# A change to a kernel

A Trainium2 kernel in raw Bass. Each change is traced through the code before it is run; then its result is given, and at the end why.

## The inputs

From the reference program:

~~~python
D_MODEL = 2048
BATCH = 1
SEQ = 256
DEPTH = 1
DEC_BATCH = 8
DEC_SEQ = 1
PAST_LEN = 2048
PAGE_SIZE = 128
D_MIX = D_MODEL
D_CONF = D_MIX // 2
D_LRU = D_MIX - D_CONF
N_CONF_GROUPS = 8
N_LRU_HEADS = 8
LRU_HEAD_DIM = D_LRU // N_LRU_HEADS
CONF_KERNEL = 31
LRU_CONV = 4
LRU_C = 8.0
N_GROUPS = 4
EXPERTS_PER_GROUP = 8
N_EXPERTS = N_GROUPS * EXPERTS_PER_GROUP
TOP_K = 2
D_EXPERT = D_MODEL // 4
D_PLE = 256
EPS = 1e-6
D_IN = 2 * D_CONF + 2 * D_LRU
kernel_name = "hybrid_conformer_rglru_hmoe_step"
~~~

The reference program's inputs, by name, type and shape:

~~~text
x_prompt: float32 [1, 256, 2048]
x_sample: float32 [8, 1, 2048]
state_conf_conv: float32 [1, 8, 30, 1024]
state_lru_conv: float32 [1, 8, 3, 1024]
state_lru_h: float32 [1, 8, 1024]
p_prompt: float32 [1, 1, 256, 256]
p_sample: float32 [1, 8, 1, 256]
norm1_g: float32 [1, 2048]
w_in: float32 [1, 2048, 4096]
b_in: float32 [1, 4096]
conf_dw_w: float32 [1, 31, 1024]
conf_dw_b: float32 [1, 1024]
conf_ln_g: float32 [1, 1024]
conf_ln_b: float32 [1, 1024]
lru_conv_w: float32 [1, 4, 1024]
lru_conv_b: float32 [1, 1024]
lru_wa: float32 [1, 8, 128, 128]
lru_ba: float32 [1, 8, 128]
lru_wx: float32 [1, 8, 128, 128]
lru_bx: float32 [1, 8, 128]
lru_lambda: float32 [1, 1024]
w_out: float32 [1, 2048, 2048]
norm2_g: float32 [1, 2048]
w_grp: float32 [1, 2048, 4]
b_grp: float32 [1, 4]
w_rt: float32 [1, 2048, 32]
b_rt: float32 [1, 32]
w_gate: float32 [1, 32, 2048, 512]
w_up: float32 [1, 32, 2048, 512]
w_down: float32 [1, 32, 512, 2048]
ple_norm_g: float32 [1, 2048]
w_ple: float32 [1, 256, 2048]
w_pg: float32 [1, 2048, 2048]
b_pg: float32 [1, 2048]
final_g: float32 [2048]
~~~

## The kernel

This version passes the check below. Parts that the changes do not touch are left out, as marked.

~~~python
import numpy as np
import concourse.bass as bass
from concourse import mybir
from concourse.alu_op_type import AluOpType as ALU
ACT = mybir.ActivationFunctionType
F32 = mybir.dt.float32
I32 = mybir.dt.int32
U32 = mybir.dt.uint32
AX = mybir.AxisListType.X
D = 2048
SEQ = 256
NB = 8
TOK = SEQ + NB
# ... lines 14 to 16 left out
E = 32
NG = 4
EG = E // NG
F = D // 4
DP = 256
EPS = 1e-6
P = 128
KD = D // P
TC = DC // P
ROWS = [P, P, NB]
NS = 12
CH_IN = 32
CH_OUT = 16
CH_PLE = 2
CH_FRONT = CH_IN + CH_OUT + CH_PLE
CH_EXP = 12
CH_PG0 = CH_FRONT + E * CH_EXP
WIN = 64
# ... lines 35 to 40 stand in the diff
V_N1, V_PN, V_BIN, V_BPG, V_DWB, V_LNG, V_LNB = 248, 264, 280, 312, 328, 336, 344
V_LW, V_LB, V_BA, V_BX, V_LAM, V_H0 = 352, 384, 392, 400, 408, 416
NV = 480
GROUP_COL = [0, 256, 512, 768, 2048, 2560, 3072, 3584]
UW = CK - 1 + TOK
LW = LK - 1 + TOK
CT_IN, CT_OUT, CT_PLE, CT_PG = 0, 32, 48, 64
def build(nc, a, o):
    top = [((nc.sbuf_base + 31) // 32) * 32]
    def region(size):
        at = top[0]
        top[0] += size
        assert top[0] <= nc.sbuf_usable_end, (top[0], nc.sbuf_usable_end)
        return at
    def place(name, shape, dt, at):
        return nc.alloc_sbuf_tensor_at(name, shape, dt, offset=at)
    def sem(name):
# ... lines 58 to 64 stand in the diff
    ring = place("ring", [P, NS, D], F32, r_ring)
    h = place("h", [P, 3, D], F32, r_h)
    U = place("U", [P, TC, UW], F32, r_big)
    at = r_big + TC * UW * 4
    mix = place("mix", [P, KD, TOK], F32, at)
    stage = place("stage", [P, 2, DC], F32, at)
    lstage = place("lstage", [P, DC], F32, at + 8192)
    vrow = place("vrow", [P, 5, P], F32, at + 12288)
    ptmp = place("ptmp", [P, 240], F32, at + 14848)
    at += KD * TOK * 4
    L = place("L", [P, TC, LW], F32, at)
    at += TC * LW * 4
    wr = place("wr", [P, KD, NG + E], F32, at)
    at += KD * (NG + E) * 4
    br = place("br", [P, NG + E], F32, at)
# ... lines 80 to 88 stand in the diff
    xdump = place("xdump", [P, 2, D], F32, r_xs)
    sdump = place("sdump", [P, 512], F32, r_xs + 12288)
    dg = place("dg", [P, 3, P], F32, r_xs + 16896)
    g1 = place("g1", [P, 3, D], F32, r_xs + 16896)
    lxc = place("lxc", [P, TC, TOK], F32, r_xs)
    wa = place("wa", [P, TC, P], F32, r_xs + 8448)
    wx = place("wx", [P, TC, P], F32, r_xs + 8448 + 4096)
    R = place("R", [P, 4, TOK], F32, r_xs + 16640)
    I = place("I", [P, 2, TOK], F32, r_xs + 20864)
    sc_out = place("sc_out", [P, DC], F32, r_xs)
    sl_out = place("sl_out", [P, DC], F32, r_xs + 4096)
    sh_out = place("sh_out", [P, DC], F32, r_xs + 8192)
# ... lines 101 to 115 stand in the diff
    vT = place("vT", [P, NV], F32, at + 1024)
    T = place("T", [P, 4, TOK], F32, at + 2944)
    pconv = place("pconv", [P, TC, NB], F32, at + 2944)
    sqp = place("sqp", [P, 3, 4], F32, r_const + 10560)
    g2n = place("g2n", [P, KD], F32, r_const + 10496)
    zeros = place("zeros", [P, 512], F32, at + 3200)
    sq = place("sq", [P, 2, TOK], F32, at + 7168)
    plru = place("plru", [P, TC, NB], F32, at + 7168)
    sg = place("sg", [P, TOK], F32, at + 9280)
    g2 = place("g2", [P, KD], F32, at + 10336)
    negc = place("negc", [P, TC], F32, at + 10400)
    ssum = place("ssum", [P, 4], F32, at + 10432)
    rstd = place("rstd", [P, 4], F32, at + 10464)
# ... lines 129 to 131 left out
    ra = at + 2944
    rsz = [0]
    def rt(name, shape, dt=F32):
        n = 4
        for s in shape[1:]:
            n *= s
        x = place(name, shape, dt, ra + rsz[0])
        rsz[0] += (n + 31) // 32 * 32
        assert rsz[0] <= 7392
# ... lines 141 to 146 stand in the diff
    gmx = rt("gmx", [P, 3, 8])
    gix = rt("gix", [P, 3, 8], U32)
    gf = rt("gf", [P, 3])
    gex = rt("gex", [P, 3, NG])
    gw = rt("gw", [P, 3])
    oh4 = rt("oh4", [P, 3, NG])
    el = rt("el", [P, 3, NG, EG])
    ein = rt("ein", [P, 3, EG])
# ... lines 155 to 161 left out
    cnt = rt("cnt", [P, E])
# ... lines 163 to 175 left out
    otabi = rt("otabi", [P, 2], I32)
    ps = nc.alloc_psum_tensor("ps", [P, 8, 512], F32)
    y_dram = nc.dram_tensor("y_sorted", (YROWS, D), F32, kind="Internal").ap()
    ov_dram = nc.dram_tensor("over_table", (MAX_OVER, 2), I32, kind="Internal").ap()
# ... lines 180 to 189 left out
    iotas_ready = sem("iotas_ready")
# ... lines 191 to 203 left out
    acc_full = sem("acc_full")
# ... lines 205 to 237 left out
    rx_ready = sem("rx_ready")
    logits_full = sem("logits_full")
    softmax_in = sem("softmax_in")
    softmax_out = sem("softmax_out")
    assigned = sem("assigned")
    ranks_full = sem("ranks_full")
    table_ready = sem("table_ready")
# ... lines 245 to 258 stand in the diff
    over_out = sem("over_out")
    over_free = sem("over_free")
    rows_back = [sem(f"rows_back{c}") for c in range(3)]
    h2_ready = sem("h2_ready")
    pg_ready = sem("pg_ready")
    prod_ready = sem("prod_ready")
    y_ready = sem("y_ready")
# ... lines 266 to 269 left out
    def chunk_view(n):
# ... lines 271 to 281 left out
        if n < CH_FRONT:
            v = a["w_ple"].rearrange("l (k p) c -> p (l k) c", p=P)
            return v[:, n - CH_FRONT + 2:n - CH_FRONT + 3, :], D
# ... lines 285 to 289 left out
    def used(n):
        if n < CH_IN + CH_OUT:
            if n % 4 == 3:
                return acc_full, n + 1
            return chunk_used, 3 * (n // 4) + n % 4 + 1
        if n < CH_FRONT:
            return acc_full, CT_PG
        m = n - CH_PG0
        if m % 4 == 3:
            return acc_full, CT_PG + m + 1
        return chunk_used, 3 * (CH_IN + CH_OUT) // 4 + 6 * E + 3 * (m // 4) + m % 4 + 1
    def used_expert(e, j):
        if j in (6, 7):
            return main["products"], e + 1
        if j == CH_EXP - 1:
            return main["down"], e + 1
# ... lines 306 to 315 left out
    def down_view(e, t):
        return a["w_down"].rearrange("l e (t p) d -> t p (l e) d", p=P)[t, :, bass.ds(e, 1), :]
    def expert_view(e, j):
        if j < 8:
            return (gate_v, up_v)[j % 2][:, bass.ds(e, 1), j // 2 * D:(j // 2 + 1) * D]
        return down_view(e, j - 8)
    @block.sync
    def _(sp):
        def load(n):
# ... lines 325 to 329 left out
            if w == 256:
                dst = ring[:, slot(n), :].rearrange("p (k h c) -> p k h c", c=w, h=2)
                for half in range(2):
                    sp.dma_start(dst[:, :, half, :], src[half]).then_inc(slot_loaded[slot(n)], 16)
# ... lines 334 to 337 left out
        sp.dma_start(h[0:NB, 2, :], a["x_sample"][:, 0, :]).then_inc(x_loaded[2], 16)
        sp.dma_start(h[:, 0, :], a["x_prompt"][0, 0:P, :]).then_inc(x_loaded[0], 16)
        for n, (dst, src) in enumerate(row_loads(a, vrow, stage, lstage, g2)):
# ... lines 341 to 350 left out
        with sp.Fori(1, E) as e:
# ... lines 352 to 356 left out
        n_over = sp.value_load(offs[0:1, 40:41], min_val=0, max_val=MAX_OVER)
        with sp.If(n_over > 0):
            sp.wait_ge(main["down"], E)
            with sp.Fori(0, n_over) as i:
                e = sp.value_load(ov_dram[bass.ds(i, 1), 0:1], min_val=0, max_val=E - 1)
# ... lines 362 to 374 left out
    def _(pool):
        pool.memset(ident[:, :], 0.0).then_inc(consts_ready, 1)
        pool.memset(ones[:, :], 1.0).then_inc(consts_ready, 1)
        pool.memset(U[:, :, 0:CK - 1], 0.0).then_inc(consts_ready, 1)
        pool.memset(L[:, :, 0:LK - 1], 0.0).then_inc(consts_ready, 1)
        pool.memset(zeros[:, :], 0.0).then_inc(zeros_ready, 1)
        pool.wait_ge(consts_ready, 4)
        pool.affine_select(out=ident[:, :], in_=ident[:, :], compare_op=ALU.not_equal, fill=1.0,
                           base=0, pattern=[[-1, P]], channel_multiplier=1).then_inc(consts_ready, 1)
        pool.dma_start(o["conf_sample"][0, :, 0:CK - 2, :], a["state_conf_conv"][0, :, 1:CK - 1, :])\
            .then_inc(state_out, 16)
        pool.dma_start(o["lru_sample"][0, :, 0:LK - 2, :], a["state_lru_conv"][0, :, 1:LK - 1, :])\
# ... lines 387 to 395 stand in the diff
        pool.wait_ge(tail_taken, 2)
        pool.dma_start(o["lru_prompt"][0, 0, :, :], sl_out[0:LK - 1, :]).then_inc(state_out, 16)
        pool.dma_start(o["lru_sample"][0, :, LK - 2, :], sl_out[LK - 1:LK - 1 + NB, :]).then_inc(state_out, 16)
        pool.wait_ge(tail_taken, 3)
        pool.dma_start(o["h_prompt"][0, :, :], sh_out[0:1, :]).then_inc(state_out, 16)
        pool.dma_start(o["h_sample"][0, :, :], sh_out[1:1 + NB, :]).then_inc(state_out, 16)
        pool.memset(tri[:, :], 1.0).then_inc(iotas_ready, 1)
        pool.wait_ge(iotas_ready, 1)
        pool.affine_select(out=tri[:, :], in_=tri[:, :], compare_op=ALU.is_gt, fill=0.0, base=0,
                           pattern=[[1, P]], channel_multiplier=-1).then_inc(iotas_ready, 1)
        pool.iota(i32r[:, :], [[1, E]], base=0, channel_multiplier=0,
                  allow_small_or_imprecise_dtypes=True).then_inc(iotas_ready, 1)
        pool.iota(win64[:, :], [[WIN, 4]], base=WIN, channel_multiplier=0,
                  allow_small_or_imprecise_dtypes=True).then_inc(iotas_ready, 1)
# ... lines 410 to 441 stand in the diff
                pool.indirect_dma_start(g[0:r, c, :], None, y_dram[:, :],
                                        bass.IndirectOffsetOnAxis(ap=rowix[0:r, q, c:c + 1], axis=0))\
                    .then_inc(rows_back[c], 16)
        pool.wait_ge(state_out, 16 * 8)
    @block.tensor
    def _(pe):
        def turn(out, src, r):
            if r == P:
                return pe.transpose(out, src, ident[:, :])
            return pe.matmul(out, src, ident[:, :], start=True, stop=True)
        def dense(n, chunk0, rhs, kt, wait_k=None):
            if CT_OUT <= n - 3 < CT_PLE:
# ... lines 454 to 456 left out
            for k in range(kt):
                if kt == KD:
                    ch, kk = chunk0 + k // 4, k % 4
                    w = ring[:, slot(ch), kk * 512 + (n % 4) * P:kk * 512 + (n % 4) * P + P]
                    first, done = n % 4 == 0 and kk == 0, n % 4 == 3 and kk == 3
                else:
                    ch = chunk0 + k
                    w = ring[:, slot(ch), (n - CT_PLE) * P:(n - CT_PLE + 1) * P]
                    first, done = n == CT_PLE, False
                if first:
# ... lines 467 to 469 left out
                mm = pe.matmul(ps[:, n % 3, 0:TOK], w, rhs[:, k, :], start=(k == 0), stop=(k == kt - 1))
                if done and k < kt - 1:
                    mm.then_inc(chunk_used, 1)
            mm.then_inc(acc_full, 1)
# ... lines 474 to 477 left out
        for b in range(5):
            w = widths[b]
            last = pe.transpose(ps[:, 7, c0:c0 + w], vrow[0:w, b, :], ident[0:w, 0:w])
            c0 += w
        last.then_inc(vec_turned, 1)
        def turn_states(first):
            if first == 0:
                pe.wait_ge(late_rows, 32)
            for j in range(first, first + 4):
# ... lines 487 to 489 left out
                pe.transpose(ps[:, b, 0:120], stage[0:120, 0, j * P:(j + 1) * P], ident[0:120, 0:120])
                pe.transpose(ps[:, b, 120:240], stage[0:120, 1, j * P:(j + 1) * P], ident[0:120, 0:120])\
                    .then_inc(state_turned, 1)
        def turn_lru_states():
            pe.wait_ge(vec_ready, 1)
            for j in range(TC):
                last = pe.transpose(ps[:, 7, j * 24:(j + 1) * 24], lstage[0:24, j * P:(j + 1) * P], ident[0:24, 0:24])
            last.then_inc(state_turned, 1)
        def turn_x(base, src, ready):
            pe.wait_ge(dg_ready, ready)
            for k in range(KD):
                if k >= 4:
                    if k % 2 == 0:
                        pe.wait_ge(xT_dve, base + k // 2 - 1)
                    else:
                        pe.wait_ge(xT_act, base + k // 2 - 1)
# ... lines 506 to 518 left out
        def mean():
            pe.wait_ge(conv_done, TC)
            for j in range(TC):
                mm = pe.matmul(ps[:, 6, 0:TOK], ones[:, :], mix[:, j, :], start=(j == 0), stop=(j == TC - 1))
            mm.then_inc(mean_full, 1)
        def var(p):
            pe.wait_ge(sq_ready, 2 * p + 2)
            for j in range(2 * p, 2 * p + 2):
                mm = pe.matmul(ps[:, 7, 0:TOK], ones[:, :], sq[:, j % 2, :], start=(j == 0), stop=(j == TC - 1))
            mm.then_inc(sq_used, 1)
# ... lines 529 to 560 left out
        def turn_tails(which):
# ... lines 562 to 564 left out
            for j in range(TC):
                src, r = [(U[:, j, SEQ:UW], CK - 1 + NB), (L[:, j, SEQ:LW], LK - 1 + NB), (htail[:, j, :], 1 + NB)][which]
                last = turn(ps[0:r, 5 + j // 4, (j % 4) * P:(j % 4 + 1) * P], src, r)
            last.then_inc(tail_turned, 1)
        def turn_router(m):
# ... lines 570 to 574 left out
            for c in range(3):
                r = ROWS[c]
                last = pe.transpose(ps[:, 6, c * P:c * P + r], h[0:r, c, m * P:(m + 1) * P], ident[0:r, 0:r])
            last.then_inc(r_turned, 1)
        def logits(m):
# ... lines 580 to 582 left out
            for c in range(3):
                r = ROWS[c]
                mm = pe.matmul(ps[0:r, 7, c * 64:c * 64 + NG + E], rxT[:, m % 3, c * P:c * P + r], wr[:, m, :],
                               start=(m == 0 and c == 0), stop=(m == KD - 1), skip_group_check=True)
            if m == KD - 1:
                mm.then_inc(logits_full, 1)
        for n in range(CT_OUT, CT_PLE):
# ... lines 590 to 599 left out
            if m in (8, 9):
# ... lines 601 to 606 left out
                for c in range(3):
                    r = ROWS[c]
                    last = pe.transpose(ps[:, 5, c * P:c * P + r], prow[0:r, c, k * P:(k + 1) * P], ident[0:r, 0:r])
                last.then_inc(p_turned, 1)
        turn_back(KD - 1, 0)
        logits(KD - 3)
        turn_router(KD - 2)
        logits(KD - 2)
# ... lines 615 to 621 stand in the diff
        for c in range(3):
            r = ROWS[c]
            for cc in range(c + 1):
                rr = ROWS[cc]
                pe.matmul(ps[0:r, 6, c * 64:c * 64 + E], ones[0:rr, 0:r] if cc < c else tri[0:r, 0:r],
                          asg[0:rr, cc, :], start=(cc == 0), stop=(cc == c))
        for c in range(3):
# ... lines 629 to 650 stand in the diff
                loaded(2 * j + 1)
                for kk in range(4):
                    k = 4 * j + kk
                    for part in range(2):
                        mm = pe.matmul(ps[part * WIN:(part + 1) * WIN, 0, :], xwin[:, k, :],
                                       ring[:, slots[2 * j + part], kk * F:(kk + 1) * F],
                                       start=(k == 0), stop=(k == KD - 1))
# ... lines 658 to 663 stand in the diff
                               ident[WIN:2 * WIN, WIN:2 * WIN], start=True, stop=True)
            mm.then_inc(sems["turned"], 1)
            pe.wait_ge(sems["hid"], i + 1)
            for t in range(4):
                loaded(8 + t)
                for b in range(2):
                    for half in range(2):
                        q = 2 * half + b
                        mm = pe.matmul(ps[half * WIN:(half + 1) * WIN, 2 + b, :], hid[:, t, :],
# ... lines 673 to 688 stand in the diff
                expert(i, extra, list(range(CH_EXP)), over_wait, False)
        turn_x(8, lambda c, k: h[0:ROWS[c], c, k * P:(k + 1) * P], 6)
        def wait_xT3(k):
            if k % 2 == 0:
                pe.wait_ge(xT_dve, 8 + k // 2 + 1)
            else:
                pe.wait_ge(xT_act, 8 + k // 2 + 1)
        def turn_prod(m):
# ... lines 697 to 703 left out
        for n in range(CT_PG, CT_PG + KD):
            dense(n, CH_PG0 + 4 * ((n - CT_PG) // 4), xT, KD, wait_xT3 if n == CT_PG else None)
            if n > CT_PG:
                turn_prod(n - CT_PG - 1)
        turn_prod(KD - 1)
    @block.scalar
    def _(act):
# ... lines 711 to 714 left out
        def link(ins):
            step(ins)
            act.wait_ge(act_order, order[0])
# ... lines 718 to 734 left out
        link(act.activation(spt[:, 0, :], spt[:, 0, :], ACT.Exp, scale=-1.0))
        step(act.activation(spt[:, 1, :], spt[:, 0, :], ACT.Ln, bias=ones[:, 0:1]))
        def take_xT(base, gain):
            for k in range(1, KD, 2):
                act.wait_ge(x_turned, 2 * base + k + 1)
                act.activation(xT[:, k, :], ps[:, 3 + k % 4, 0:TOK], ACT.Copy, scale=gain(k)).then_inc(xT_act, 1)
# ... lines 741 to 748 left out
        def quarter_squares(q, base, dump):
            act.wait_ge(h_added, base + 4 * q + 4)
# ... lines 751 to 758 left out
            if j >= 2:
                act.wait_ge(i_used, j - 1)
            act.activation(I[:, j % 2, :], ps[:, 4, 0:TOK], ACT.Sigmoid, bias=vT[:, V_BX + j:V_BX + j + 1])\
                .then_inc(gates_taken, 1)
        def decays(b):
            act.wait_ge(gates_taken, 4 * b + 4)
            act.wait_ge(vec_ready, 2)
            if b:
                act.wait_ge(scan_done, 1)
            else:
                act.wait_ge(y_out, 32)
            for j in range(4):
                act.activation(T[:, j, :], R[:, j, :], ACT.Tanh, scale=negc[:, 4 * b + j:4 * b + j + 1])
            for j in range(4):
                last = act.activation(R[:, j, :], R[:, j, :], ACT.Exp, scale=negc[:, 4 * b + j:4 * b + j + 1])
            last.then_inc(tanh_ready, 1)
            act.wait_ge(z_ready, b + 1)
            act.activation(T[:, :, :], T[:, :, :], ACT.Sqrt, scale=-1.0).then_inc(beta_ready, 1)
        for n in range(CT_OUT):
            g, i = n // 4, n % 4
            col = V_BIN + GROUP_COL[g] // P + (i if g >= 4 else i % 2 + i // 2 * TC)
            bias = vT[:, col:col + 1]
            bank = ps[:, n % 3, 0:TOK]
            act.wait_ge(acc_full, n + 1)
# ... lines 783 to 812 left out
        for j in range(TC):
            act.wait_ge(scaled, j + 1)
            act.activation(mix[:, j, :], mix[:, j, :], ACT.Silu, scale=vT[:, V_LNG + j:V_LNG + j + 1],
                           bias=vT[:, V_LNB + j:V_LNB + j + 1]).then_inc(mixc_ready, 1)
        def take_router(m):
            act.wait_ge(r_turned, m + 1)
            act.activation(rxT[:, m % 3, :], ps[:, 6, 0:TOK], ACT.Copy, scale=g2n[:, m:m + 1]).then_inc(rx_ready, 1)
        for m in range(KD):
            n = CT_OUT + m
            act.wait_ge(acc_full, n + 1)
            if m >= 2:
                act.wait_ge(h_turned, m - 1)
            act.activation(hT[:, m % 2, :], ps[:, n % 3, 0:TOK], ACT.Copy).then_inc(hT_ready, 1)
# ... lines 826 to 829 left out
            if m in (9, 10):
                act.wait_ge(p_turned, m - 8)
                act.activation(pT[:, m - 9, :], ps[:, 5, 0:TOK], ACT.Copy).then_inc(pT_ready, 1)
        take_router(KD - 2)
        take_router(KD - 1)
        quarter_squares(3, 0, sdump)
        act.wait_ge(ms_ready, 2)
        act.activation(ssum[:, 0:3], ssum[:, 0:3], ACT.Sqrt).then_inc(root_ready, 1)
# ... lines 838 to 844 stand in the diff
            act.wait_ge(acc_full, n + 1)
            act.activation(pleT[:, m, :], ps[:, n % 3, 0:TOK], ACT.Copy).then_inc(acc_free, 1)
        for c in range(3):
# ... lines 848 to 875 stand in the diff
            act.wait_ge(h2_ready, n + 1)
            squares(g0[0:r, c, :], h[0:r, c, :], ssum[0:r, c:c + 1])
        act.wait_ge(ms_ready, 3)
        act.activation(ssum[:, 0:3], ssum[:, 0:3], ACT.Sqrt).then_inc(root_ready, 1)
        act.dma_start(fing[:, :], a["final_g"].partition_broadcast(P)).then_inc(fing_loaded, 16)
        take_xT(8, lambda k: vT[:, V_PN + k:V_PN + k + 1])
        for m in range(KD):
            n = CT_PG + m
            act.wait_ge(acc_full, n + 1)
# ... lines 885 to 894 left out
        act.activation(hg[:, 1, :], hg[:, 1, :], ACT.Copy, scale=rstd[:, 1:2]).then_inc(y_act, 1)
# ... lines 896 to 898 left out
    def _(dve):
# ... lines 900 to 904 left out
        def link(ins):
            dve.wait_ge(dve_order, step(ins))
        def stt(out, in0, s, in1, op0, op1):
            return dve.scalar_tensor_tensor(out=out, in0=in0, scalar=s, in1=in1, op0=op0, op1=op1)
        def inverse_rms(n):
            dve.tensor_scalar(ssum[:, 0:3], ssum[:, 0:3], 1.0 / D, EPS, ALU.mult, ALU.add).then_inc(ms_ready, 1)
            dve.wait_ge(root_ready, n)
            return dve.reciprocal(rstd[:, 0:3], ssum[:, 0:3])
        def diagonals():
            for c in range(3):
                r = ROWS[c]
                dve.tensor_scalar(dg[0:r, c, 0:r], ident[0:r, 0:r], rstd[0:r, c:c + 1], None, ALU.mult)\
# ... lines 917 to 929 left out
        def take_xT(base, gain):
            for k in range(0, KD, 2):
                dve.wait_ge(x_turned, 2 * base + k + 1)
# ... lines 933 to 948 left out
        for j in range(TC):
            dve.wait_ge(state_turned, j + 1)
            link(dve.tensor_tensor(ptmp[:, :].rearrange("p (b t) -> p b t", b=NB),
                                   ps[:, 3 + j % 4, 0:240].rearrange("p (b t) -> p b t", b=NB),
                                   cw[:, j:j + 1, :].broadcast_to([P, NB, CK - 1]), ALU.mult))
            dve.tensor_reduce(pconv[:, j, :], ptmp[:, :].rearrange("p (b t) -> p b t", b=NB), AX, ALU.add)\
                .then_inc(state_used, 1)
            dve.wait_ge(state_used, j + 1)
        link(dve.tensor_tensor(pconv[:, :, :], pconv[:, :, :],
                               vT[:, V_DWB:V_DWB + TC].unsqueeze(2).broadcast_to([P, TC, NB]), ALU.add))
        dve.wait_ge(state_turned, TC + 1)
        lw = vT[:, V_LW:V_LW + TC * (LK - 1)].rearrange("p (t c) -> p c t", c=TC)
        for j in range(TC):
            link(dve.tensor_tensor(ptmp[:, 0:24].rearrange("p (b t) -> p b t", b=NB),
                                   ps[:, 7, j * 24:(j + 1) * 24].rearrange("p (b t) -> p b t", b=NB),
                                   lw[:, j:j + 1, :].broadcast_to([P, NB, LK - 1]), ALU.mult))
            link(dve.tensor_reduce(plru[:, j, :], ptmp[:, 0:24].rearrange("p (b t) -> p b t", b=NB), AX, ALU.add))
        link(dve.tensor_tensor(plru[:, :, :], plru[:, :, :],
                               vT[:, V_LB:V_LB + TC].unsqueeze(2).broadcast_to([P, TC, NB]), ALU.add))
        dve.wait_ge(consts_ready, 5)
        for p in range(0, TC, 2):
# ... lines 970 to 986 left out
            for j in (p, p + 1):
                w = vT[:, (CK - 1) * TC + j:(CK - 1) * TC + j + 1]
                stt(mix[:, j, SEQ:TOK], U[:, j, UW - NB:UW], w, pconv[:, j, :], ALU.mult, ALU.add)\
                    .then_inc(conv_done, 1)
        def lconv(j):
# ... lines 992 to 999 left out
            stt(lxc[:, j, SEQ:TOK], L[:, j, LW - NB:LW], w, plru[:, j, :], ALU.mult, ALU.add).then_inc(lconv_done, 1)
        def gated(j):
# ... lines 1002 to 1031 left out
        for j in range(4):
            lconv(4 + j)
            gated(j)
        recur(0)
        gelu_mul(0)
        gated(4)
# ... lines 1038 to 1040 left out
        for j in range(1, 4):
            gelu_mul(j)
            gated(4 + j)
# ... lines 1044 to 1055 left out
        def add_back(m, base):
            dve.wait_ge(h_turned, base + m + 1)
# ... lines 1058 to 1060 left out
            dve.tensor_tensor(h[0:NB, 2, cols], h[0:NB, 2, cols], b[0:NB, 2 * P:3 * P], ALU.add).then_inc(h_added, 1)
        for m in range(KD):
            add_back(m, 0)
            if m in (2, 4, 6):
                w = m // 2 - 1
                dst, r = [(sc_out, CK - 1 + NB), (sl_out, LK - 1 + NB), (sh_out, 1 + NB)][w]
# ... lines 1067 to 1089 left out
        link(dve.tensor_tensor(gex[:, :, :], logit[:, :, 0:NG], gmx[:, :, 0:1].broadcast_to([P, 3, NG]), ALU.subtract))
        dve.wait_ge(iotas_ready, 5)
        link(dve.tensor_tensor(oh4[:, :, :], i32r[:, 0:NG].unsqueeze(1).broadcast_to([P, 3, NG]),
                               gf[:, :].unsqueeze(2).broadcast_to([P, 3, NG]), ALU.is_equal))
        for c in range(3):
            last = dve.tensor_tensor(el[:, c, :, :], logit[:, c, NG:].rearrange("p (g j) -> p g j", g=NG),
                                     oh4[:, c, :].unsqueeze(2).broadcast_to([P, NG, EG]), ALU.mult)
# ... lines 1097 to 1107 left out
        for q in range(2):
            last = stt(ef[:, :, q], gf[:, :], float(EG), ef[:, :, q], ALU.mult, ALU.add)
        link(last)
        for q in range(2):
            last = dve.tensor_tensor(oh[:, q, :, :], i32r[:, :].unsqueeze(1).broadcast_to([P, 3, E]),
                                     ef[:, :, q].unsqueeze(2).broadcast_to([P, 3, E]), ALU.is_equal)
# ... lines 1114 to 1118 left out
        dve.tensor_copy(rank[0:NB, 2, :], rk[0:NB, 2, 0:E])
        link(dve.tensor_copy(cnt[:, :], ps[:, 6, 192:192 + E]))
        link(dve.tensor_tensor_scan(off[:, :], ones[:, 0:E], cnt[:, :], 0.0, ALU.mult, ALU.add))
        link(dve.tensor_tensor(off[:, :], off[:, :], cnt[:, :], ALU.subtract))
        for q in range(2):
            link(dve.tensor_tensor(prod[:, :, :], oh[:, q, :, :], rank[:, :, :], ALU.mult))
            link(dve.tensor_reduce(rnk[:, q, :], prod[:, :, :], AX, ALU.add))
            link(dve.tensor_tensor(prod[:, :, :], oh[:, q, :, :], off[:, :].unsqueeze(1).broadcast_to([P, 3, E]), ALU.mult))
            link(dve.tensor_reduce(pos[:, q, :], prod[:, :, :], AX, ALU.add))
        link(dve.tensor_tensor(pos[:, :, :], pos[:, :, :], rnk[:, :, :], ALU.add))
        dve.wait_ge(iotas_ready, 6)
        for c in range(3):
            r = ROWS[c]
            link(dve.tensor_scalar(onehot[0:r, c, :], iota[0:r, :], pos[0:r, 0, c:c + 1], None, ALU.is_equal))
            stt(onehot[0:r, c, :], iota[0:r, :], pos[0:r, 1, c:c + 1], onehot[0:r, c, :], ALU.is_equal, ALU.add)\
                .then_inc(hot_ready, 1)
        dve.wait_ge(softmax_out, 1)
        link(dve.tensor_reduce(gw[:, :], gex[:, :, :], AX, ALU.add))
        link(dve.tensor_scalar(wts[:, 1, :], ex[:, :], 1.0, None, ALU.add))
        link(dve.tensor_tensor(gw[:, :], gw[:, :], wts[:, 1, :], ALU.mult))
        link(dve.reciprocal(wts[:, 0, :], gw[:, :]))
        link(dve.tensor_tensor(wts[:, 1, :], wts[:, 0, :], ex[:, :], ALU.mult))
        link(dve.tensor_scalar(rnk[:, :, :], rnk[:, :, :], float(WIN), float(XW), ALU.is_ge, ALU.mult))
# ... lines 1142 to 1147 stand in the diff
        ov = over[:, :, :].rearrange("p e c -> p (e c)")
        oi = oidx[:, :, :].rearrange("p e c -> p (e c)")
        link(dve.tensor_tensor_scan(oi, ones[:, :], ov, 0.0, ALU.mult, ALU.add))
        link(dve.tensor_copy(offs[0:1, 40:41], oi[0:1, E * 4 - 1:E * 4]))
        link(dve.tensor_tensor(oi, oi, ov, ALU.subtract))
        link(dve.tensor_scalar(osel[:, :, :], oidx[:, :, :], pidx[:, 0:1], None, ALU.is_equal))
        link(dve.tensor_tensor(osel[:, :, :], osel[:, :, :], over[:, :, :], ALU.mult))
        link(dve.tensor_tensor(opr[:, :, :], osel[:, :, :], i32r[:, :].unsqueeze(2).broadcast_to([P, E, 4]), ALU.mult))
        link(dve.tensor_reduce(otab[:, 0:1], opr[:, :, :].rearrange("p e c -> p (e c)"), AX, ALU.add))
        link(dve.tensor_tensor(opr[:, :, :], off[:, :].unsqueeze(2).broadcast_to([P, E, 4]), wb, ALU.add))
# ... lines 1158 to 1175 stand in the diff
                .then_inc(sems["gated"], 1)
            dve.wait_ge(sems["turned"], i + 1)
            dve.tensor_copy(hid[:, :, :].rearrange("p t w -> p (t w)"), ps[:, 1, 0:4 * WIN]).then_inc(sems["hid"], 1)
# ... lines 1179 to 1201 stand in the diff
            r = ROWS[c]
            dve.wait_ge(rows_back[c], 32)
            link(stt(h[0:r, c, :], g0[0:r, c, :], wts[0:r, 0, c:c + 1], h[0:r, c, :], ALU.mult, ALU.add))
            stt(h[0:r, c, :], g1[0:r, c, :], wts[0:r, 1, c:c + 1], h[0:r, c, :], ALU.mult, ALU.add).then_inc(h2_ready, 1)
        dve.wait_ge(ssq_act, 2 + 12 + 3)
        link(inverse_rms(3))
        diagonals()
        take_xT(8, lambda k: vT[:, V_PN + k:V_PN + k + 1])
        dve.wait_ge(fing_loaded, 16)
        def final_gain(q):
            cols = slice(512 * q, 512 * (q + 1))
            dve.wait_ge(h_added, KD + 4 * q + 4)
            dve.tensor_tensor(hg[:, 0:2, cols], h[:, 0:2, cols], fing[:, cols].unsqueeze(1).broadcast_to([P, 2, 512]),
                              ALU.mult)
            link(dve.tensor_tensor(hg[0:NB, 2, cols], h[0:NB, 2, cols], fing[0:NB, cols], ALU.mult))
        for m in range(KD):
            dve.wait_ge(acc_free, freed(CT_PG + m))
# ... lines 1219 to 1234 left out
def row_loads(a, vrow, stage, lstage, g2):
    def rows(x):
# ... lines 1237 to 1240 left out
    at = 0
    for name, n in (("norm1_g", 16), ("ple_norm_g", 16), ("b_in", 32), ("b_pg", 16), ("conf_dw_b", 8),
                    ("conf_ln_g", 8), ("conf_ln_b", 8)):
        yield vrow[at:at + n, 2, :], rows(a[name])
        at += n
    yield vrow[0:32, 3, :], a["lru_conv_w"].rearrange("l t (c p) -> (l t c) p", p=P)
    yield vrow[32:40, 3, :], rows(a["lru_conv_b"])
    yield vrow[40:48, 3, :], a["lru_ba"].rearrange("l h j -> (l h) j")
    yield vrow[48:56, 3, :], a["lru_bx"].rearrange("l h j -> (l h) j")
    yield vrow[56:64, 3, :], rows(a["lru_lambda"])
    yield vrow[64:128, 3, :], a["state_lru_h"].rearrange("l b (c p) -> (l b c) p", p=P)
    yield vrow[0:16, 4, :], rows(a["norm2_g"])
    yield g2[:, :], a["norm2_g"].rearrange("l (p k) -> p (l k)", k=KD)
# ... lines 1254 to 1259 left out
OUTPUTS = [("y_prompt", (1, SEQ, D)), ("y_sample", (NB, 1, D)), ("conf_prompt", (1, 1, CK - 1, DC)),
           ("conf_sample", (1, NB, CK - 1, DC)), ("lru_prompt", (1, 1, LK - 1, DC)),
           ("lru_sample", (1, NB, LK - 1, DC)), ("h_prompt", (1, 1, DC)), ("h_sample", (1, NB, DC))]
# ... lines 1263 to 1278 left out
~~~

## The check

Each version is built for the chip and then run in the instruction-level simulator with its race detector on. The run must end, and the outputs must be finite and agree with the reference within bounds. A version can fail by a data race, a semaphore race, a deadlock, NaN or inf, wrong values, a read of memory that it has not written, or a refusal by the build. The simulator fills memory that was never written with NaN and refuses most reads of bytes that still belong to an earlier tile.

## Change 1, to the kernel above

~~~diff
--- before.py
+++ after.py
@@ -35,6 +35,9 @@
 NSLOT = 2 * TOK
 XW = NSLOT + WIN
 HALF = NSLOT // 2
+PLE_FIRST = 8
+LOW = WIN // 2
+R_BIG = 37888
 YROWS = -(-2 * XW // (2 * P)) * 2 * P
 MAX_OVER = NSLOT // WIN
 V_CW = 0
@@ -58,7 +61,7 @@
         return nc.alloc_semaphore(name)
     r_ring = region(NS * 8192)
     r_h = region(3 * 8192)
-    r_big = region(KD * XW * 4)
+    r_big = region(R_BIG)
     r_xs = region(3 * 8192)
     r_xt = region(KD * TOK * 4)
     r_const = region(10616)
@@ -80,9 +83,10 @@
     at += 160
     htail = place("htail", [P, TC, NB + 1], F32, at)
     at += 288
-    assert at <= r_big + KD * XW * 4
+    assert at <= r_big + R_BIG
     sdump2 = place("sdump2", [P, 512], F32, r_big + 4 * 8192)
-    xsort = place("xsort", [P, KD, XW], F32, r_big)
+    ysb = place("ysb", [P, 2, D // 2], F32, r_big)
+    xrow = place("xrow", [P, 2, 512], F32, r_big + 8192)
     g0 = place("g0", [P, 3, D], F32, r_big)
     hg = place("hg", [P, 3, D], F32, r_big)
     fing = place("fing", [P, D], F32, r_big + 3 * 8192)
@@ -101,15 +105,15 @@
     pleT = place("pleT", [P, KD, TOK], F32, r_xs)
     xT = place("xT", [P, KD, TOK], F32, r_xt)
     hT = place("hT", [P, 2, TOK], F32, r_xt)
-    onehot = place("onehot", [P, 3, NSLOT], F32, r_xt)
-    iota = place("iota", [P, NSLOT], F32, r_xt + 6336)
+    onehot = place("onehot", [P, 3, XW], F32, r_xt)
+    iota = place("iota", [P, XW], F32, r_xt + 7104)
     rxT = place("rxT", [P, 3, TOK], F32, r_xt + 13632)
     prow = place("prow", [P, 3, DP], F32, r_xt + 8448)
     pT = place("pT", [P, 2, TOK], F32, r_xt + 11520)
-    xwin = place("xwin", [P, KD, WIN], F32, r_xt)
-    ysb = place("ysb", [P, 2, D // 2], F32, r_xt + 4096)
-    hid = place("hid", [P, 4, WIN], F32, r_xt + 12288)
-    sgl = place("sgl", [P, F], F32, r_xt + 13312)
+    xwin = place("xwin", [P, KD, WIN], F32, r_xt + 7104)
+    hid = place("hid", [P, 4, WIN], F32, r_xt + 11200)
+    wslot = place("wslot", [P, 3, WIN], F32, r_xt + 14272)
+    sgl = place("sgl", [P, F], F32, r_xt + 12224)
     at = r_const
     ident = place("ident", [P, P], F32, at)
     ones = place("ones", [P, P], F32, at + 512)
@@ -141,6 +145,8 @@
         return x
     offs = rt("offs", [1, 64], I32)
     wts = rt("wts", [P, 2, 3])
+    high = place("high", [1, 2, 40], I32, r_big + 36864)
+    highf = place("highf", [1, 2, E], F32, r_big + 37184)
     rowix = rt("rowix", [P, 2, 3], I32)
     logit = rt("logit", [P, 3, NG + E])
     gl = rt("gl", [P, 3, 8])
@@ -245,14 +251,11 @@
     table_out = sem("table_out")
     hot_ready = sem("hot_ready")
     onehot_ready = sem("onehot_ready")
-    sort_full = sem("sort_full")
-    sort_dve = sem("sort_dve")
-    sort_act = sem("sort_act")
-    pad_ready = sem("pad_ready")
     p_turned = sem("p_turned")
     pT_ready = sem("pT_ready")
     y_out = sem("y_out")
-    expert_steps = ("window", "products", "silu", "gated", "turned", "hid", "down", "evac")
+    y_high = sem("y_high")
+    expert_steps = ("slots", "gathered", "rows", "rows_turned", "window", "products", "silu", "gated", "turned", "hid", "down", "evac")
     main = {n: sem(f"main_{n}") for n in expert_steps}
     extra = {n: sem(f"extra_{n}") for n in expert_steps}
     over_loaded = sem("over_loaded")
@@ -387,9 +390,9 @@
             .then_inc(state_out, 16)
         pool.wait_ge(acc_full, 8)
         pool.wait_ge(zeros_ready, 1)
-        for x in range(2):
-            pool.dma_start(y_dram[x * YROWS // 2:(x + 1) * YROWS // 2, :].rearrange("(p r) (a b) -> p (r a) b", p=P, b=512),
-                           zeros[:, :].unsqueeze(1).broadcast_to([P, YROWS // P * 2, 512])).then_inc(y_out, 16)
+        for x in range(4):
+            pool.dma_start(y_dram[x * YROWS // 4:(x + 1) * YROWS // 4, :].rearrange("(p r) (a b) -> p (r a) b", p=WIN, b=512),
+                           zeros[0:WIN, :].unsqueeze(1).broadcast_to([WIN, YROWS // WIN, 512])).then_inc(y_out, 16)
         pool.wait_ge(tail_taken, 1)
         pool.dma_start(o["conf_prompt"][0, 0, :, :], sc_out[0:CK - 1, :]).then_inc(state_out, 16)
         pool.dma_start(o["conf_sample"][0, :, CK - 2, :], sc_out[CK - 1:CK - 1 + NB, :]).then_inc(state_out, 16)
@@ -410,32 +413,50 @@
         pool.iota(pidx[:, :], [[0, 1]], base=0, channel_multiplier=1,
                   allow_small_or_imprecise_dtypes=True).then_inc(iotas_ready, 1)
         pool.wait_ge(acc_full, CT_OUT)
-        pool.iota(iota[:, :], [[1, NSLOT]], base=0, channel_multiplier=0,
-                  allow_small_or_imprecise_dtypes=True).then_inc(iotas_ready, 1)
         pool.dma_start(prow[:, 0:2, :], a["p_prompt"][0, 0].rearrange("(c p) d -> p c d", p=P)).then_inc(p_loaded, 16)
         pool.dma_start(prow[0:NB, 2, :], a["p_sample"][0, :, 0, :]).then_inc(p_loaded, 16)
+        pool.wait_ge(p_turned, 2)
+        pool.iota(iota[:, :], [[1, XW]], base=0, channel_multiplier=0,
+                  allow_small_or_imprecise_dtypes=True).then_inc(iotas_ready, 1)
         pool.wait_ge(table_ready, 1)
         pool.dma_start(ov_dram[:, :], otabi[0:MAX_OVER, :]).then_inc(table_out, 16)
-        def rows_of(row):
-            return y_dram[bass.ds(row, WIN), :].rearrange("r (h c) -> h r c", h=2)
+        def store(row, buf, first, n, out_sem):
+            for half in range(2):
+                pool.dma_start(y_dram[bass.ds(row, n), half * D // 2:(half + 1) * D // 2],
+                               ysb[half * WIN + first:half * WIN + first + n, buf, :]).then_inc(out_sem, 16)
+        def take_slots(start, sems):
+            pool.tensor_copy(wslot[:, 0:2, :], onehot[:, 0:2, bass.ds(start, WIN)])
+            pool.tensor_copy(wslot[0:NB, 2, :], onehot[0:NB, 2, bass.ds(start, WIN)]).then_inc(sems["slots"], 1)
+        pool.wait_ge(onehot_ready, 3)
+        pool.wait_ge(acc_full, CT_PG)
+        take_slots(0, main)
         with pool.Fori(0, E, 2) as e2:
             for par in range(2):
+                following = pool.value_load(offs[0:1, bass.ds(e2 + par + 1, 1)], min_val=0, max_val=NSLOT)
+                pool.wait_ge(main["gathered"], e2 + par + 1)
+                take_slots(following, main)
                 start = pool.value_load(offs[0:1, bass.ds(e2 + par, 1)], min_val=0, max_val=NSLOT)
                 pool.wait_ge(main["evac"], 2 * (e2 + par) + 2)
-                pool.wait_ge(y_out, 16 * (e2 + par + 2))
-                pool.dma_start(rows_of(start), ysb[:, par, :]).then_inc(y_out, 16)
+                pool.wait_ge(y_out, 32 * (e2 + par + 2))
+                tokens = pool.value_load(high[0:1, 0, bass.ds(e2 + par, 1)], min_val=0, max_val=NSLOT)
+                with pool.If(tokens > LOW):
+                    stored = pool.value_load(high[0:1, 1, bass.ds(e2 + par, 1)], min_val=32, max_val=32 * E)
+                    store(start + LOW, par, LOW, WIN - LOW, y_high)
+                    pool.wait_ge(y_high, stored)
+                store(start, par, 0, LOW, y_out)
+        pool.wait_ge(main["slots"], E + 1)
         pool.wait_ge(table_out, 16)
         n_over = pool.value_load(offs[0:1, 40:41], min_val=0, max_val=MAX_OVER)
-        pool.wait_ge(y_out, 16 * (E + 2))
+        pool.wait_ge(y_out, 32 * (E + 2))
         with pool.If(n_over > 0):
             pool.sem_inc(over_free, 1)
             with pool.Fori(0, n_over) as i:
                 start = pool.value_load(ov_dram[bass.ds(i, 1), 1:2], min_val=0, max_val=NSLOT)
+                take_slots(start, extra)
                 pool.wait_ge(extra["evac"], 2 * i + 2)
-                pool.dma_start(rows_of(start + XW), ysb[:, 0, :]).then_inc(over_out, 16)
-                pool.wait_ge(over_out, 16 * (i + 1))
+                store(start + XW, 0, 0, WIN, over_out)
+                pool.wait_ge(over_out, 32 * (i + 1))
                 pool.sem_inc(over_free, 1)
-        pool.wait_ge(main["window"], E + 1)
         for c in (2, 0, 1):
             r = ROWS[c]
             for q, g in ((0, g0), (1, g1)):
@@ -615,7 +636,7 @@
         turn_router(KD - 1)
         logits(KD - 1)
         pe.wait_ge(pT_ready, 2)
-        for n in range(CT_PLE, CT_PLE + 12):
+        for n in range(CT_PLE, CT_PLE + PLE_FIRST):
             dense(n, CH_IN + CH_OUT, pT, 2)
         pe.wait_ge(assigned, 1)
         pe.wait_ge(iotas_ready, 5)
@@ -629,22 +650,28 @@
             mm = pe.matmul(ps[:, 6, 192:192 + E], ones[0:ROWS[c], :], asg[0:ROWS[c], c, :],
                            start=(c == 0), stop=(c == 2))
         mm.then_inc(ranks_full, 1)
-        for n in range(CT_PLE + 12, CT_PG):
+        for n in range(CT_PLE + PLE_FIRST, CT_PG):
             dense(n, CH_IN + CH_OUT, pT, 2)
-        pe.wait_ge(onehot_ready, 3)
-        m = 0
-        for half in range(2):
-            for k in range(KD):
-                if m >= 2:
-                    pe.wait_ge(sort_dve if m % 2 == 0 else sort_act, m // 2)
+        def gather(i, sems):
+            pe.wait_ge(sems["slots"], i + 1)
+            for b in range(2):
                 for c in range(3):
                     r = ROWS[c]
-                    mm = pe.matmul(ps[:, 4 + m % 2, 0:HALF], h[0:r, c, k:D:KD],
-                                   onehot[0:r, c, half * HALF:(half + 1) * HALF], start=(c == 0), stop=(c == 2))
-                mm.then_inc(sort_full, 1)
-                m += 1
+                    for half in range(2):
+                        q = 2 * half + b
+                        mm = pe.matmul(ps[half * WIN:(half + 1) * WIN, 4 + b, :].rearrange("w (k p) -> w k p", k=4),
+                                       wslot[0:r, c, :],
+                                       h[0:r, c, :].rearrange("t (p k) -> t k p", k=KD)[:, 4 * q:4 * q + 4, :],
+                                       start=(c == 0), stop=(c == 2))
+            mm.then_inc(sems["gathered"], 1)
+        def turn_rows(i, sems):
+            pe.wait_ge(sems["rows"], 2 * i + 2)
+            for b in range(2):
+                for kk in range(4):
+                    last = pe.transpose(ps[:, 6 + b, kk * P:(kk + 1) * P], xrow[:, b, kk * P:(kk + 1) * P], ident[:, :])
+            last.then_inc(sems["rows_turned"], 1)
         pe.wait_ge(acc_free, freed(CT_PG - 1))
-        def expert(i, sems, slots, loaded, release_chunks):
+        def expert(i, sems, slots, loaded, release_chunks, following=False):
             pe.wait_ge(sems["window"], i + 1)
             for j in range(4):
                 loaded(2 * j)
@@ -658,6 +685,8 @@
                 if j < 3 and release_chunks:
                     mm.then_inc(chunk_used, 1)
             mm.then_inc(sems["products"], 1)
+            if following:
+                gather(i + 1, sems)
             pe.wait_ge(sems["gated"], i + 1)
             for t in range(4):
                 mm = pe.matmul(ps[:, 1, t * WIN:(t + 1) * WIN], sgl[WIN:2 * WIN, t * P:(t + 1) * P],
@@ -673,16 +702,25 @@
                                        ring[:, slots[8 + t], q * 512:(q + 1) * 512], start=(t == 0), stop=(t == 3))
                 if t < 3 and release_chunks:
                     mm.then_inc(chunk_used, 1)
+                if t == 1 and following:
+                    turn_rows(i + 1, sems)
             mm.then_inc(sems["down"], 1)
         main_slots = [slot(CH_FRONT + j) for j in range(CH_EXP)]
-        with pe.Fori(0, E) as e:
+        def main_expert(e, following):
             def main_loaded(j):
                 pe.wait_ge(slot_loaded[main_slots[j]], e * 16 + slot_count(CH_FRONT + j))
-            expert(e, main, main_slots, main_loaded, True)
+            expert(e, main, main_slots, main_loaded, True, following)
+        gather(0, main)
+        turn_rows(0, main)
+        with pe.Fori(0, E - 1) as e:
+            main_expert(e, True)
+        main_expert(E - 1, False)
         pe.wait_ge(table_out, 16)
         n_over = pe.value_load(offs[0:1, 40:41], min_val=0, max_val=MAX_OVER)
         with pe.If(n_over > 0):
             with pe.Fori(0, n_over) as i:
+                gather(i, extra)
+                turn_rows(i, extra)
                 def over_wait(j):
                     if j == 0:
                         pe.wait_ge(over_loaded, 16 * CH_EXP * (i + 1))
@@ -838,7 +876,7 @@
         act.wait_ge(state_out, 16 * 8)
         for m in range(KD):
             n = CT_PLE + m
-            if m == 12:
+            if m == PLE_FIRST:
                 act.wait_ge(softmax_in, 1)
                 act.activation(gex[:, :, :], gex[:, :, :], ACT.Exp)
                 act.activation(ex[:, :], ex[:, :], ACT.Exp).then_inc(softmax_out, 1)
@@ -848,28 +886,31 @@
             r = ROWS[c]
             act.wait_ge(hot_ready, c + 1)
             act.activation(onehot[0:r, c, :], onehot[0:r, c, :], ACT.Copy, scale=rstd[0:r, c:c + 1]).then_inc(onehot_ready, 1)
-        act.wait_ge(pad_ready, 1)
-        for m in range(1, 2 * KD, 2):
-            half, k = m // KD, m % KD
-            act.wait_ge(sort_full, m + 1)
-            act.activation(xsort[:, k, half * HALF:(half + 1) * HALF], ps[:, 5, 0:HALF], ACT.Copy,
-                           scale=g2[:, k:k + 1]).then_inc(sort_act, 1)
-        def expert(i, par, sems):
+        def take_rows(i, sems):
+            act.wait_ge(sems["gathered"], i + 1)
+            act.activation(xrow[:, 0, :], ps[:, 4, :], ACT.Copy).then_inc(sems["rows"], 1)
+        def expert(i, par, sems, following=False):
             act.wait_ge(sems["products"], i + 1)
             act.activation(sgl[WIN:2 * WIN, :], ps[0:WIN, 0, :], ACT.Silu).then_inc(sems["silu"], 1)
+            if following:
+                take_rows(i + 1, sems)
             act.wait_ge(sems["down"], i + 1)
             if sems is main:
-                act.wait_ge(y_out, (i + 1) * 16)
+                act.wait_ge(y_out, (i + 1) * 32)
             act.activation(ysb[:, par, 0:512], ps[:, 2, :], ACT.Copy).then_inc(sems["evac"], 1)
         act.wait_ge(table_ready, 1)
-        with act.Fori(0, E, 2) as e2:
+        take_rows(0, main)
+        with act.Fori(0, E - 2, 2) as e2:
             for par in range(2):
-                expert(e2 + par, par, main)
+                expert(e2 + par, par, main, True)
+        expert(E - 2, 0, main, True)
+        expert(E - 1, 1, main)
         act.wait_ge(table_out, 16)
         n_over = act.value_load(offs[0:1, 40:41], min_val=0, max_val=MAX_OVER)
         with act.If(n_over > 0):
             with act.Fori(0, n_over) as i:
                 act.wait_ge(over_free, i + 1)
+                take_rows(i, extra)
                 expert(i, 0, extra)
         for n, c in enumerate((2, 0, 1)):
             r = ROWS[c]
@@ -1142,6 +1183,11 @@
         link(dve.tensor_tensor(rowix[:, :, :], pos[:, :, :], rnk[:, :, :], ALU.add))
         link(dve.tensor_copy(offs[0:1, 0:E], off[0:1, :]))
         link(dve.memset(offs[0:1, E:E + 1], NSLOT))
+        link(dve.tensor_scalar(highf[:, 0, :], cnt[0:1, :], float(LOW), None, ALU.is_gt))
+        link(dve.tensor_tensor_scan(highf[:, 1, :], ones[0:1, 0:E], highf[:, 0, :], 0.0, ALU.mult, ALU.add))
+        link(dve.tensor_scalar(highf[:, 1, :], highf[:, 1, :], 32.0, None, ALU.mult))
+        dve.tensor_copy(high[:, 1, 0:E], highf[:, 1, :])
+        link(dve.tensor_copy(high[:, 0, 0:E], cnt[0:1, :]))
         cb = cnt[:, :].unsqueeze(2).broadcast_to([P, E, 4])
         wb = win64[:, :].unsqueeze(1).broadcast_to([P, E, 4])
         link(dve.tensor_tensor(over[:, :, :], cb, wb, ALU.is_gt))
@@ -1158,18 +1204,16 @@
         link(dve.tensor_tensor(opr[:, :, :], opr[:, :, :], osel[:, :, :], ALU.mult))
         link(dve.tensor_reduce(otab[:, 1:2], opr[:, :, :].rearrange("p e c -> p (e c)"), AX, ALU.add))
         dve.tensor_copy(otabi[:, :], otab[:, :]).then_inc(table_ready, 1)
-        dve.memset(xsort[:, :, NSLOT:XW], 0.0).then_inc(pad_ready, 1)
-        for m in range(0, 2 * KD, 2):
-            half, k = m // KD, m % KD
-            dve.wait_ge(sort_full, m + 1)
-            dve.tensor_scalar(xsort[:, k, half * HALF:(half + 1) * HALF], ps[:, 4, 0:HALF], g2[:, k:k + 1], None,
-                              ALU.mult).then_inc(sort_dve, 1)
-        dve.wait_ge(sort_dve, KD)
-        dve.wait_ge(sort_act, KD)
-        dve.wait_ge(table_ready, 1)
         dve.wait_ge(acc_full, CT_PG)
-        def take_window(start, window):
-            dve.tensor_copy(xwin[:, :, :], xsort[:, :, bass.ds(start, WIN)]).then_inc(window, 1)
+        def take_rows(i, sems):
+            dve.wait_ge(sems["gathered"], i + 1)
+            dve.tensor_copy(xrow[:, 1, :], ps[:, 5, :]).then_inc(sems["rows"], 1)
+        def take_window(i, sems):
+            dve.wait_ge(sems["rows_turned"], i + 1)
+            dve.tensor_tensor(xwin[:, :, :].rearrange("p (h x) w -> p x h w", h=2),
+                              ps[:, 6:8, :].rearrange("p b (k h w) -> p (b k) h w", h=2, w=WIN),
+                              g2[:, :].rearrange("p (h x) -> p x h", h=2).unsqueeze(3).broadcast_to([P, 8, 2, WIN]),
+                              ALU.mult).then_inc(sems["window"], 1)
         def expert(i, sems):
             dve.wait_ge(sems["silu"], i + 1)
             dve.tensor_tensor(sgl[WIN:2 * WIN, :], sgl[WIN:2 * WIN, :], ps[WIN:2 * WIN, 0, :], ALU.mult)\
@@ -1179,23 +1223,28 @@
         def take_results(i, par, sems):
             dve.wait_ge(sems["down"], i + 1)
             if sems is main:
-                dve.wait_ge(y_out, (i + 1) * 16)
+                dve.wait_ge(y_out, (i + 1) * 32)
             dve.tensor_copy(ysb[:, par, 512:1024], ps[:, 3, :]).then_inc(sems["evac"], 1)
-        take_window(0, main["window"])
-        with dve.Fori(0, E, 2) as e2:
+        take_rows(0, main)
+        take_window(0, main)
+        with dve.Fori(0, E - 2, 2) as e2:
             for par in range(2):
                 expert(e2 + par, main)
-                start = dve.value_load(offs[0:1, bass.ds(e2 + par + 1, 1)], min_val=0, max_val=NSLOT)
-                take_window(start, main["window"])
+                take_rows(e2 + par + 1, main)
+                take_window(e2 + par + 1, main)
                 take_results(e2 + par, par, main)
+        expert(E - 2, main)
+        take_rows(E - 1, main)
+        take_window(E - 1, main)
+        take_results(E - 2, 0, main)
+        expert(E - 1, main)
+        take_results(E - 1, 1, main)
         dve.wait_ge(table_out, 16)
         n_over = dve.value_load(offs[0:1, 40:41], min_val=0, max_val=MAX_OVER)
         with dve.If(n_over > 0):
-            dve.wait_ge(main["window"], E + 1)
-            dve.wait_ge(main["down"], E)
             with dve.Fori(0, n_over) as i:
-                start = dve.value_load(ov_dram[bass.ds(i, 1), 1:2], min_val=0, max_val=NSLOT)
-                take_window(start, extra["window"])
+                take_rows(i, extra)
+                take_window(i, extra)
                 expert(i, extra)
                 take_results(i, 0, extra)
         for c in (2, 0, 1):
~~~

### Trace

1. The hunks in order.
 - Constants: `PLE_FIRST`, `LOW` = 32, `R_BIG` = 37888, and `region(R_BIG)` for r_big.
 - `xsort` goes. `ysb` moves to r_big+0 and `xrow` is new at r_big+8192.
 - r_xt: `onehot` and `iota` widen to XW; `xwin`, `hid`, `sgl` move; `wslot` is new.
 - `high`, `highf` at r_big+36864 and +37184.
 - Semaphores: the sort ones and `pad_ready` go; `y_high`, `slots`, `gathered`, `rows`, `rows_turned` arrive.
 - Pool: four zeroing DMAs instead of two on `y_out`, iota later, `take_slots`, split stores.
 - PE: `gather` in banks 4 and 5, `turn_rows` in banks 6 and 7.
 - ACT and DVE: `take_rows`, `take_window`, counts of 32 on `y_out`.
 - DVE: `high` computed before `table_ready`.

2. Layout of r_big. U takes 8·294·4 = 9408, mix 16896 to 26304, L 8544 to 34848, wr 2304 to 37152, br 160 to 37312, htail 288 to 37600, below 37888. `highf` ends at 37440. `high`/`highf` lie over the tail of wr, over br and htail, whose readers (logits, bias add, tail transposes) precede the ranks DVE has already consumed. The region shrinks, so space is no question.

3. Layout of r_xt (16896 bytes). XW = 592; onehot is 3·592·4 = 7104. iota occupies 7104–9472, xwin 7104–11200, hid to 12224, sgl to 14272, wslot to 15040. Does iota destroy prow (8448–11520)? `pool.wait_ge(p_turned, 2)` stands before the iota, so both reads of prow are done. wslot and sgl overlie rxT and pT; take_slots waits `acc_full, CT_PG`, after PE's last use. The iota is still the sixth increment of `iotas_ready`, as DVE's `wait_ge(iotas_ready, 6)` expects. Columns 528–591 of onehot are written by the compare and are zero.

4. Is the gather legal and correctly permuted? Rows half·64+w of bank 4+b hold features p·16+4q+kk with q = 2·half+b. The two halves lie in different quadrants, so their `start` flags do not clear each other: the Trainium skill's PSUM page gives the zero region as bank × written quadrants. After the transposes, column kk·128+half·64+w of bank 6+b is k = 8·half+4b+kk. `take_window` writes k = h·8+x with x = 4b+kk and multiplies by g2 in the same split. The pattern has three free dimensions, with b and k mergeable (512 = 4·128). Only one input is in PSUM. The values agree.

5. Do the loops deadlock or reuse early? At i = 0, Pool gives slots 1, PE gathers, rows reach 2, rows_turned 1, window 1. In trip i, PE issues gather(i+1) before waiting `gated`; it needs slots i+2, which Pool raises after gathered i+1. At i = 30 slots 32 comes from Pool trip 30. Pool trip 31 waits gathered 32 and loads offs[32] = 528, slicing 528–592, in bounds. Total slots is 33 = E+1, as the final wait asks. Banks 4 and 5 are rewritten after `window` i+1, which follows both row copies; banks 6 and 7 likewise; xwin is rewritten after `rows_turned`, behind PE's products. These close.

6. The split stores. `y_high` counts 32 per expert with more than 32 tokens; the scan times 32 includes the current expert, so `stored` is its own total. The high half is complete before the low half is issued, and later starts overwrite in order. `y_out` in trip e: 64 from zeroing plus 32e = 32(e+2), matching Pool's wait. ACT and DVE before reusing a buffer wait 32(i+1) = 64+32(i−1), the store of i−2 included. g0 over ysb and xrow follows `y_out, 32 * (E + 2)` and the over-loop's waits. These close too.

7. Zeroing DMAs: YROWS = ceil(1184/256)·256 = 1280; a quarter is 320 rows, p = 64 gives 5 rows by 4 blocks = 20 = YROWS//WIN, so the shapes match. The total on `y_out` is now 4·16 = 64 where it was 32. Who else waits on that total? `decays(b)` on ACT, untouched by the diff: `else: act.wait_ge(y_out, 32)`.

8. What does that wait protect? `zeros` is at at+3200 to at+5248. `T` is [P, 4, 264] at at+2944 to at+7168 and covers it whole. The next instruction in decays(0) writes `T[:, j, :]` with Tanh, j = 0 covering 2944–4000. Before the change, 32 meant both readers of `zeros` had finished. Now 32 is reached with two DMAs' worth of increments out of four, and the other two may still read `zeros[0:WIN, :]` on partitions 0–63, which T also writes.

9. Does another line order them? In decays(0), `gates_taken` 4 and `vec_ready` 2 precede the write; neither comes from Pool after the DMAs complete. Pool itself first waits `y_out` in the expert loop, far later. ACT's `state_out` wait comes after the LRU part and counts other DMAs. The DMA page of the Trainium skill says DMAs on one queue are not ordered in completion and only the full count shows that the data has landed, so even FIFO treatment would leave the third and fourth DMAs open. The suspicion holds: a read of `zeros` against ACT's write of T, with nothing between them.

10. The wait at 32 with 64 in flight could also be described as a semaphore reached by different increments, so a semaphore report is the second possibility. If the DMAs of one queue count in issue order, what remains is the memory conflict. Should the reads actually come late, y rows would hold tanh values instead of zeros, mostly overwritten later; that is less immediate.

11. Weighing: the new pipeline, layout and store counts hold in every trip traced. The stale count in `decays` is present on every schedule as missing ordering, and it stands early in the program. The forecast is a data race on the bytes shared by `zeros` and `T`.

Verdict before the run: it fails with a data race (chance of passing: 8 in 100).

### Result

The version failed with a semaphore race.

~~~text
SemaphoreRace: Activation (I-3078) waits for semaphore $183 y_out >= 32, which can be met by Pool (I-510) (incremented it to 16), Pool (I-511) (incremented it to 32) and also by Pool (I-512) (incremented it to 48), Pool (I-513) (incremented it to 64): on hardware the wait may pass after either.
~~~

## Trying a fix

Steps 7 to 9 found this fault: `act.wait_ge(y_out, 32)` in `decays` is the stale total. Pool I-510 to I-513 are the four zeroing DMAs raising `y_out` to 64, unordered among themselves, so Activation I-3078 needs all 64 before `T` overwrites `zeros`.

~~~diff
--- before.py
+++ after.py
@@ -805,5 +805,5 @@
                 act.wait_ge(scan_done, 1)
             else:
-                act.wait_ge(y_out, 32)
+                act.wait_ge(y_out, 64)
             for j in range(4):
                 act.activation(T[:, j, :], R[:, j, :], ACT.Tanh, scale=negc[:, 4 * b + j:4 * b + j + 1])
~~~

All four zeroing DMAs raise `y_out` to exactly 64, and the first store waits for that same 64, so no increment can stand in for another. The expert waits at i = 0 still ask for 32 of 64, but they are older in form: 16 of 32 passed before the change, behind the full wait in `decays`. No deadlock arises. The main risk is a second fault in the new gather pipeline that the early stop hid. Chance of passing: 80 in 100.

The patched version passed the check.

The pass confirms that the full count of 64 ends the semaphore race and that the new pipeline held no further fault in this run; the patched version was not run on a chip. The patch cures the fault: the bound again equals everything the zeroing DMAs add. It gives up no part of the change and adds no more order than the old full count gave. The printed code shows no second place to mend.

## Why change 1 failed

A wait for at least a count of DMA increments, if no earlier wait has already shown that count, races when a DMA increment it leaves uncounted is ordered neither after the wait nor after the increments it counts. Before the change there were two zeroing DMAs, so the bound of 32 in `decays` was their whole total and left none uncounted.

A chip can be harmed. The Trainium skill's DMA page says that only the full count shows completion and that DMAs sharing a semaphore can fill each other's count. A zeroing DMA still reading `zeros` could copy tanh values into `y_dram`; whether they would reach an output was not run.

The trace in hindsight. Steps 7 to 9 found the cause. The miss is in the choice of class. Step 10 saw "a semaphore reached by different increments" and put it second, and step 11 named the data race on `zeros` and `T`. Step 10 ranked it so on the condition that "the DMAs of one queue count in issue order", which step 9 had just set aside and which the message denies with "on hardware the wait may pass after either". The fault is met at the wait itself, before the Tanh that writes `T`.

Step 9's "the third and fourth DMAs open" holds under the FIFO treatment it names; without completion order, any of the four may be unfinished at 32.

Step 10's "mostly overwritten later" is not borne out by the code: the main stores reach only rows 0 to 559 of the 1280, and after the zeroing the rows from `XW` on are written only by the overflow stores. Step 2's "The region shrinks" is false, though harmless: the old size `KD * XW * 4` is 16·592·4 = 37888, the same as `R_BIG`. The conclusion of steps 5 and 6 that the loops and stores close agrees with the pass of the patched version.

To carry over. When a change alters how many DMAs increment a semaphore, look up every wait on it, those outside the diff included. If a DMA increment that a wait leaves uncounted is ordered neither after the wait nor after the increments it counts, and no earlier wait has already shown that count, the wait is itself a semaphore race, here met before the memory access it fails to guard. Where an earlier wait for the full total already stands before it, as for the expert waits at i = 0, the lower count is harmless.
